# A change to a kernel

A Trainium2 kernel in Tile for eight cores. Each change is traced through the code before it is run; then its result is given, and at the end why.

## The inputs

From the reference program:

~~~python
D_MODEL = 2048
BATCH = 1
SEQ = 256
DEPTH = 1
CHUNK = 64
Q_BLOCK = 128
N_BRANCH = 3
D_RNN = D_MODEL // 2
N_RNN_BLOCKS = 8
RNN_BLOCK = D_RNN // N_RNN_BLOCKS
CONV_WIDTH = 4
LRU_C = 8.0
N_HEADS = 8
HEAD_DIM = 128
D_ATTN = N_HEADS * HEAD_DIM
D_POOL = D_MODEL // 2
POOL_WINDOWS = (2, 4, 8, 16)
N_POOL_GROUPS = 4
POOL_GROUP = D_POOL // N_POOL_GROUPS
D_FF = ((-(-8 * D_MODEL // 3) + 255) // 256) * 256
NORM_EPS = 1e-6
IN_SIZES = (D_RNN, D_RNN, D_ATTN, D_ATTN, D_ATTN, N_HEADS, D_POOL, N_BRANCH * D_MODEL)
D_IN = D_RNN * 2 + D_ATTN * 3 + N_HEADS + D_POOL + N_BRANCH * D_MODEL
kernel_name = "hybrid_rglru_fox_pool_block"
_drawn_inputs = setup_float32
def setup_float32(seed: int = 0) -> dict:
    key = jax.random.key(0)
    ks = jax.random.split(key, 24)
    f32 = jnp.float32
    nrm = lambda k, shape, s: jax.random.normal(k, shape, f32) * s
    a8 = jax.random.uniform(ks[10], (DEPTH, D_RNN), f32, 0.9, 0.999)
    a = a8 ** (1.0 / LRU_C)
    lru_lambda = jnp.log(a) - jnp.log1p(-a)
    return {
        "x": jax.random.normal(ks[0], (BATCH, SEQ, D_MODEL), f32),
        "g_mix": 1.0 + nrm(ks[1], (DEPTH, D_MODEL), 0.05),
        "w_in": nrm(ks[2], (DEPTH, D_MODEL, D_IN), D_MODEL ** -0.5),
        "b_forget": jax.random.uniform(ks[3], (DEPTH, N_HEADS), f32, 1.0, 4.0),
        "conv_w": nrm(ks[4], (DEPTH, CONV_WIDTH, D_RNN), CONV_WIDTH ** -0.5),
        "conv_b": nrm(ks[5], (DEPTH, D_RNN), 0.02),
        "w_rg": nrm(ks[6], (DEPTH, N_RNN_BLOCKS, RNN_BLOCK, RNN_BLOCK), RNN_BLOCK ** -0.5),
        "b_rg": nrm(ks[7], (DEPTH, D_RNN), 0.02),
        "w_ig": nrm(ks[8], (DEPTH, N_RNN_BLOCKS, RNN_BLOCK, RNN_BLOCK), RNN_BLOCK ** -0.5),
        "b_ig": nrm(ks[9], (DEPTH, D_RNN), 0.02),
        "lru_lambda": lru_lambda,
        "w_pool": nrm(ks[11], (DEPTH, N_POOL_GROUPS, POOL_GROUP, POOL_GROUP), POOL_GROUP ** -0.5),
        "pool_scale": 1.0 + nrm(ks[12], (DEPTH, D_POOL), 0.1),
        "w_branch_rnn": nrm(ks[13], (DEPTH, D_RNN, D_MODEL), D_RNN ** -0.5),
        "w_branch_attn": nrm(ks[14], (DEPTH, D_ATTN, D_MODEL), D_ATTN ** -0.5),
        "w_branch_pool": nrm(ks[15], (DEPTH, D_POOL, D_MODEL), D_POOL ** -0.5),
        "w_out": nrm(ks[16], (DEPTH, D_MODEL, D_MODEL), D_MODEL ** -0.5),
        "g_ffn": 1.0 + nrm(ks[17], (DEPTH, D_MODEL), 0.05),
        "w_ffn_in": nrm(ks[18], (DEPTH, D_MODEL, 2 * D_FF), D_MODEL ** -0.5),
        "w_ffn_out": nrm(ks[19], (DEPTH, D_FF, D_MODEL), D_FF ** -0.5),
        "g_final": 1.0 + nrm(ks[20], (D_MODEL,), 0.05),
    }
def setup_float32(seed=0):
    import zlib
    import numpy as np
    out = dict(_drawn_inputs(seed))
    spreads = {}
    factors = {'b_rg': 63.911, 'b_ig': 40.289}
    for name, (base, spread) in spreads.items():
        noise = np.random.default_rng([zlib.crc32(name.encode()), seed]).standard_normal(out[name].shape)
        drawn = base * np.exp(spread * noise) if base else spread * noise
        out[name] = __import__('jax').numpy.asarray(drawn.astype(out[name].dtype))
    for name, factor in factors.items():
        out[name] = (out[name] * factor).astype(out[name].dtype)
    return out
def setup_inputs():
    return {k: jnp.asarray(v).astype(jnp.bfloat16) for k, v in setup_float32(0).items()}
~~~

## The kernel

This version passes the check below. Parts that the changes do not touch are left out, as marked.

~~~python
import concourse.bass as bass
from concourse import mybir
BF = mybir.dt.bfloat16
F32 = mybir.dt.float32
ALU = mybir.AluOpType
AF = mybir.ActivationFunctionType
AX = mybir.AxisListType
ENG = mybir.EngineType
CORES = ("core_a", "core_b", "hbm")
D, S, FF = 2048, 256, 5632
FPC = FF // 8
# ... lines 12 to 19 stand in the diff
        "conv_w": (None, None, CORES),
        "conv_b": (None, CORES),
        "w_rg": (None, CORES, None, None),
        "b_rg": (None, CORES),
        "w_ig": (None, CORES, None, None),
        "b_ig": (None, CORES),
        "lru_lambda": (None, CORES),
        "w_pool": (None, ("core_a", "core_b"), None, "hbm"),
        "pool_scale": (None, CORES),
        "w_branch_rnn": (None, None, CORES),
        "w_branch_attn": (None, None, CORES),
        "w_branch_pool": (None, None, CORES),
        "w_out": (None, None, CORES),
        "g_ffn": (None, CORES),
        "w_ffn_out": (None, CORES, None),
    }
def kernel(tc, ins, outs):
    nc = tc.nc
    out = outs[0]
    pid_sp = nc.sync.partition_id()
    pid_dve = nc.vector.partition_id()
# ... lines 41 to 47 stand in the diff
            return ps.tile(shape, dt, name=name, tag="mm")
        def PQ(shape, name, dt=F32):
# ... lines 50 to 73 stand in the diff
            big.append(i)
        x = ins["x"][0].rearrange("(h p) d -> p h d", p=128)
# ... lines 76 to 137 stand in the diff
        maskn = st([128, 128], BF, "maskn")
        nc.gpsimd.memset(maskn[:], 0.0)
        nc.gpsimd.affine_select(out=maskn[:], in_=maskn[:], pattern=[[-1, 128]], compare_op=ALU.is_ge,
                                fill=-1e30, base=0, channel_multiplier=1)
        tmt = st([128, 256], F32, "tmt")
        nc.gpsimd.iota(tmt[:], pattern=[[1, 256]], base=0, channel_multiplier=-1, allow_small_or_imprecise_dtypes=True)
        tp1 = st([128, 256], F32, "tp1")
        nc.gpsimd.iota(tp1[:], pattern=[[1, 256]], base=1, channel_multiplier=0, allow_small_or_imprecise_dtypes=True)
        sp1 = st([128, 1], F32, "sp1")
        nc.gpsimd.iota(sp1[:], pattern=[[1, 1]], base=1, channel_multiplier=1, allow_small_or_imprecise_dtypes=True)
        wtab = st([128, 8], F32, "wtab")
        for g, w in enumerate((2.0, 4.0, 8.0, 16.0)):
            nc.gpsimd.memset(wtab[:, 2 * g:2 * g + 2], w)
        wsel = st([128, 1], F32, "wsel")
        nc.vector.tensor_copy(wsel[:], wtab[:, bass.ds(pid_dve, 1)])
        nwsel = st([128, 1], F32, "nwsel")
        nc.vector.tensor_scalar(out=nwsel[:], in0=wsel[:], scalar1=-1.0, scalar2=None, op0=ALU.mult)
# ... lines 155 to 159 left out
        nc.vector.scalar_tensor_tensor(out=band[:], in0=tmt[:], scalar=wsel[:], in1=band[:], op0=ALU.is_lt, op1=ALU.mult)
# ... lines 161 to 167 left out
        nc.vector.scalar_tensor_tensor(out=B1[:], in0=ident[:], scalar=nwsel[:], in1=band[:, 0:128],
                                       op0=ALU.mult, op1=ALU.add)
        vp = PQ([128, NROW], "vp", BF)
        nc.tensor.transpose(vp[:], vec[:], identb[0:NROW, 0:NROW])
        cst = st([128, NROW], F32, "cst")
        nc.vector.tensor_copy(cst[:], vp[:])
        def cc1(i):
            return cst[:, i:i + 1]
# ... lines 176 to 178 left out
        nc.scalar.activation(tn(0), cc1(R_LAM), AF.Abs)
        nc.scalar.activation(tn(1), tn(0), AF.Exp, scale=-1.0)
        nc.vector.tensor_scalar(out=tn(2), in0=tn(1), scalar1=1.0, scalar2=None, op0=ALU.add)
        nc.scalar.activation(tn(3), tn(2), AF.Ln)
        nc.vector.tensor_scalar(out=tn(4), in0=tn(2), scalar1=-1.0, scalar2=None, op0=ALU.add)
        nc.vector.tensor_scalar(out=tn(5), in0=tn(4), scalar1=0.0, scalar2=None, op0=ALU.is_equal)
        nc.vector.tensor_tensor(out=tn(4), in0=tn(4), in1=tn(5), op=ALU.add)
        nc.vector.reciprocal(tn(4), tn(4))
        nc.vector.scalar_tensor_tensor(out=tn(3), in0=tn(3), scalar=tn(4), in1=tn(5), op0=ALU.mult, op1=ALU.add)
        nc.vector.tensor_tensor(out=tn(3), in0=tn(3), in1=tn(1), op=ALU.mult)
        nc.vector.tensor_scalar(out=tn(6), in0=cc1(R_LAM), scalar1=0.0, scalar2=None, op0=ALU.min)
        nc.vector.tensor_tensor(out=tn(6), in0=tn(6), in1=tn(3), op=ALU.subtract)
        nc.vector.tensor_scalar(out=tn(7), in0=tn(6), scalar1=4.0, scalar2=None, op0=ALU.mult)
        nc.vector.tensor_scalar(out=tn(8), in0=tn(6), scalar1=-2.0, scalar2=None, op0=ALU.mult)
# ... lines 193 to 240 stand in the diff
        nc.scalar.copy(rx[:, 3:], p_rx[:])
        u = st([128, S], F32, "u")
        nc.vector.tensor_scalar(out=u[:], in0=rx[:, 0:S], scalar1=cc1(R_CW), scalar2=cc1(R_CB), op0=ALU.mult, op1=ALU.add)
        for k in range(1, 4):
            nc.vector.scalar_tensor_tensor(out=u[:], in0=rx[:, k:k + S], scalar=cc1(R_CW + k), in1=u[:],
                                           op0=ALU.mult, op1=ALU.add)
        ub = st([128, S], BF, "ub")
        nc.vector.tensor_copy(ub[:], u[:])
        p_ry = proj(w_ry, 0, "p_ry")
        p_ri = PQ([128, 2, S], "p_ri")
        nc.tensor.matmul(p_ri[:, 0, :], wrg[:], ub[:], start=True, stop=True)
        nc.tensor.matmul(p_ri[:, 1, :], wig[:], ub[:], start=True, stop=True)
        tr = st([128, S], F32, "tr", "tmt")
        ti = st([128, S], F32, "ti", "tp1")
        nc.scalar.activation(tr[:], p_ri[:, 0, :], AF.Tanh, bias=hbr, scale=0.5)
        nc.scalar.activation(ti[:], p_ri[:, 1, :], AF.Tanh, bias=hbi, scale=0.5)
        aa = st([128, S], F32, "aa", "band")
        nc.scalar.activation(aa[:], tr[:], AF.Exp, bias=ls4, scale=ls4)
        th = st([128, S], F32, "th")
        nc.scalar.activation(th[:], tr[:], AF.Tanh, bias=lsm2, scale=lsm2)
        iu = st([128, S], F32, "iu")
        nc.vector.scalar_tensor_tensor(out=iu[:], in0=ti[:], scalar=1.0, in1=u[:], op0=ALU.add, op1=ALU.mult)
        nc.vector.tensor_scalar(out=th[:], in0=th[:], scalar1=2.0 ** -60, scalar2=None, op0=ALU.max)
        ry = st([128, S], F32, "ry")
        nc.scalar.copy(ry[:], p_ry[:])
        g1 = st([128, S], F32, "g1")
        nc.gpsimd.tensor_tensor(out=g1[:], in0=ry[:], in1=ry[:], op=ALU.mult)
        nc.gpsimd.tensor_scalar(out=g1[:], in0=g1[:], scalar1=0.044715, scalar2=1.0, op0=ALU.mult, op1=ALU.add)
# ... lines 269 to 274 stand in the diff
        nc.scalar.activation(l0[:], th[:], AF.Ln)
        nc.vector.scalar_tensor_tensor(out=l0[:], in0=l0[:], scalar=0.5, in1=l1[:], op0=ALU.mult, op1=ALU.subtract)
        nc.scalar.activation(l0[:], l0[:], AF.Exp)
# ... lines 278 to 296 stand in the diff
        nc.vector.tensor_scalar(out=fl[:], in0=p_f[:], scalar1=bf32[:], scalar2=None, op0=ALU.add)
        fa = st([128, 2], F32, "fa")
        nc.scalar.activation(fa[:], fl[:], AF.Abs)
        nc.scalar.activation(fa[:], fa[:], AF.Exp, scale=-1.0)
        nc.scalar.activation(fa[:], fa[:], AF.Ln, bias=1.0)
        nc.vector.tensor_scalar(out=fl[:], in0=fl[:], scalar1=-1.0, scalar2=0.0, op0=ALU.mult, op1=ALU.max)
        nc.vector.tensor_tensor(out=fl[:], in0=fl[:], in1=fa[:], op=ALU.add)
        nls = st([128, 2, 128], F32, "nls")
        for h in range(2):
# ... lines 306 to 316 stand in the diff
        for h in range(2):
            nk = h + 1
            sc = PQ([128, nk, 128], f"sc{h}")
            for kb in range(nk):
                nc.tensor.matmul(sc[:, kb, :], qT[:, h * 128:(h + 1) * 128], kT[:, kb * 128:(kb + 1) * 128], start=True, stop=False)
                for j in range(kb):
                    nc.tensor.matmul(sc[:, kb, :], nls[:, j, :], ones[:], start=False, stop=False)
                nc.tensor.matmul(sc[:, kb, :], nls[:, kb, :], tri[:], start=False, stop=(kb != h))
                if kb == h:
                    nc.tensor.matmul(sc[:, kb, :], identb[:], maskn[:], start=False, stop=True)
            nc.vector.tensor_reduce(out=mx[:, h:h + 1], in_=sc[:], axis=AX.XY, op=ALU.max, negate=True)
            pr = prob[:, h:h + nk, :]
# ... lines 329 to 496 stand in the diff
~~~

## The check

Each version is built for the chip and then run in the instruction-level simulator with its race detector on. The run must end, and the outputs must be finite and agree with the reference within bounds. A version can fail by a data race, a semaphore race, a deadlock, NaN or inf, wrong values, a read of memory that it has not written, or a refusal by the build. The simulator fills memory that was never written with NaN and refuses most reads of bytes that still belong to an earlier tile. Tile gives a tile its slot at its first write; tiles of one tag take their slots in the order in which the code first writes them, while other ready work may be reordered; a deadlock over slots is found when the kernel is built.

## Change 1, to the kernel above

~~~diff
--- before.py
+++ after.py
@@ -12,8 +12,8 @@
 KB = D // 128
 EPS = 1e-6
 OFF_RX, OFF_RY, OFF_Q, OFF_K, OFF_V, OFF_F, OFF_P, OFF_G = 0, 1024, 2048, 3072, 4096, 5120, 5128, 6152
-R_GMIX, R_CW, R_CB, R_BR, R_BI, R_LAM, R_PS, R_GF = 0, 16, 20, 21, 22, 23, 24, 25
-NROW = 27
+R_CW, R_CB, R_BR, R_BI, R_LAM, R_PS, R_GF = 0, 4, 5, 6, 7, 8, 9
+NROW = 11
 def input_shard_spec():
     return {
         "b_forget": (None, CORES),
@@ -41,7 +41,7 @@
     from contextlib import ExitStack
     with ExitStack() as es:
         sb = es.enter_context(tc.sbuf_pool(name="sb", bufs=1))
-        wk = es.enter_context(tc.sbuf_pool(name="wk", bufs=3))
+        wk = es.enter_context(tc.sbuf_pool(name="wk", bufs=2))
         ps = es.enter_context(tc.psum_pool(name="ps", bufs=5))
         pq = es.enter_context(tc.psum_pool(name="pq", bufs=3))
         def PS(shape, name, dt=F32):
@@ -50,24 +50,30 @@
             return pq.tile(shape, dt, name=name, tag="sm")
         def st(shape, dt, name, tag=None):
             return sb.tile(shape, dt, name=name, tag=tag or name)
+        es.enter_context(tc.manual_schedule(engines={ENG.PE}))
+        G4 = [(0, 64), (64, 64), (128, 64), (192, 64)]
+        GI = [(0, 64), (64, 64), (128, 128)]
+        GO = [(0, 128), (128, 64), (192, 64)]
         ysrc = [st([128, S], BF, f"ysrc{b}") for b in range(3)]
         yall = [st([128, 8, S], BF, f"yall{b}") for b in range(3)]
-        msrc = [st([128, 2, 128], BF, f"msrc{h}") for h in range(2)]
-        mall = [st([128, 8, 2, 128], BF, f"mall{h}") for h in range(2)]
-        XW = 129
-        xsrc = [st([128, XW], F32, f"xsrc{h}") for h in range(2)]
-        xall = [st([128, 8, XW], F32, f"xall{h}") for h in range(2)]
-        rsrc = st([128, 8, 2, 2, 16], BF, "rsrc")
-        rall = st([128, 8, 2, 2, 16], BF, "rall")
-        pall = [st([128, 8, 16, 16], BF, f"pall{h}") for h in range(2)]
-        fsrc = [st([128, 256], BF, f"fsrc{h}") for h in range(2)]
-        fall = [st([128, 8, 256], BF, f"fall{h}") for h in range(2)]
-        shared = yall + mall + xall + [rall] + pall + fall
-        xt = st([128, 2, D], BF, "xt", "xt")
+        msrc = [st([128, 2, n], BF, f"msrc{i}") for i, (t0, n) in enumerate(G4)]
+        mall = [st([128, 8, 2, n], BF, f"mall{i}") for i, (t0, n) in enumerate(G4)]
+        xsrc = [st([128, n + 1], F32, f"xsrc{i}") for i, (t0, n) in enumerate(G4)]
+        xall = [st([128, 8, n + 1], F32, f"xall{i}") for i, (t0, n) in enumerate(G4)]
+        rsrc = [st([128, 8, 2, n // 8], BF, f"rsrc{i}") for i, (t0, n) in enumerate(GO)]
+        rall = [st([128, 8, 2, n // 8], BF, f"rall{i}") for i, (t0, n) in enumerate(GO)]
+        pall = [st([128, 8, 16, n // 8], BF, f"pall{i}") for i, (t0, n) in enumerate(GO)]
+        fsrc = [st([n, 256], BF, f"fsrc{i}") for i, (t0, n) in enumerate(GO)]
+        fall = [st([n, 8, 256], BF, f"fall{i}") for i, (t0, n) in enumerate(GO)]
+        shared = yall + mall + xall + rall + pall + fall
+        xh = st([128, 2, 2, D], BF, "xh", "a1")
+        xt, hn = xh[:, 0], xh[:, 1]
         big = []
-        def load(t, src):
+        def load(t, src, pace=True):
             i = nc.sync.dma_start(out=t, in_=src)
-            if len(big) >= 7:
+            if not pace:
+                return
+            if len(big) >= 8:
                 tc.add_manual_dep(i.ins, big[-3].ins.name,
                                   mybir.DependencyInfo(mybir.DependencyClass.Sync, mybir.DependencyReason.DATA),
                                   reason="pace")
@@ -76,62 +82,101 @@
         for h in range(2):
             load(xt[:, h, :], x[:, h, :])
         w_in = ins["w_in"][0].rearrange("(k p) c -> p k c", p=128)
-        vec = st([NROW, 128], BF, "vec")
-        small = nc.gpsimd
-        small.dma_start(out=vec[R_GMIX:R_GMIX + 16, :], in_=ins["g_mix"][0].rearrange("(k p) -> k p", p=128))
-        small.dma_start(out=vec[R_CW:R_CW + 4, :], in_=ins["conv_w"][0])
-        for r, n in ((R_CB, "conv_b"), (R_BR, "b_rg"), (R_BI, "b_ig"), (R_LAM, "lru_lambda"), (R_PS, "pool_scale")):
-            small.dma_start(out=vec[r:r + 1, :], in_=ins[n][:])
-        small.dma_start(out=vec[R_GF:R_GF + 2, :], in_=ins["g_ffn"][0].rearrange("(k p) -> k p", p=128))
-        bfg = st([128, 1], BF, "bfg")
-        small.dma_start(out=bfg[:], in_=ins["b_forget"][0].partition_broadcast(128))
-        gfin = st([128, 256], BF, "gfin")
-        gf2 = ins["g_final"][:].rearrange("(k f) -> k f", k=8)
-        for k in range(8):
-            small.dma_start(out=gfin[k * 16:(k + 1) * 16, :], in_=gf2[k].partition_broadcast(16))
-        def w_cols(name, off, width, stride):
-            t = st([128, KB, width], BF, name)
+        gmv = st([16, 128], BF, "gmv")
+        nc.scalar.dma_start(out=gmv[:], in_=ins["g_mix"][0].rearrange("(k p) -> k p", p=128))
+        def w_cols(name, off, width, stride, t=None):
+            if t is None:
+                t = st([128, KB, width], BF, name)
             load(t[:], w_in[:, :, bass.ds(pid_sp * stride + off, width)])
             return t
         w_rx = w_cols("w_rx", OFF_RX, 128, 128)
+        vec = st([NROW, 128], BF, "vec")
+        load(vec[R_CW:R_CW + 4, :], ins["conv_w"][0], False)
+        for r, n in ((R_CB, "conv_b"), (R_BR, "b_rg"), (R_BI, "b_ig"), (R_LAM, "lru_lambda"), (R_PS, "pool_scale")):
+            load(vec[r:r + 1, :], ins[n][:], False)
+        load(vec[R_GF:R_GF + 2, :], ins["g_ffn"][0].rearrange("(k p) -> k p", p=128), False)
         wrg = st([128, 128], BF, "wrg")
         wig = st([128, 128], BF, "wig")
-        load(wrg[:], ins["w_rg"][0, 0])
-        load(wig[:], ins["w_ig"][0, 0])
+        load(wrg[:], ins["w_rg"][0, 0], False)
+        load(wig[:], ins["w_ig"][0, 0], False)
         w_ry = w_cols("w_ry", OFF_RY, 128, 128)
+        w_g = st([128, 3, KB, 256], BF, "w_g", "a2")
+        w_cols("", OFF_G, 256, 256, w_g[:, 0])
         w_k = w_cols("w_k", OFF_K, 128, 128)
         w_q = w_cols("w_q", OFF_Q, 128, 128)
         w_f = st([128, KB, 1], BF, "w_f")
-        load(w_f[:], w_in[:, :, bass.ds(pid_sp + OFF_F, 1)])
+        load(w_f[:], w_in[:, :, bass.ds(pid_sp + OFF_F, 1)], False)
+        bfg = st([128, 1], BF, "bfg")
+        load(bfg[:], ins["b_forget"][0].partition_broadcast(128), False)
         w_v = w_cols("w_v", OFF_V, 128, 128)
+        w_cols("", OFF_G + D, 256, 256, w_g[:, 1])
         w_p = st([128, KB, 256], BF, "w_p")
         load(w_p[:], w_in[:, :, bass.ds((pid_sp // 2) * 256 + OFF_P, 256)])
         w_pl = st([128, 2, 128], BF, "w_pl")
-        load(w_pl[:], ins["w_pool"][0, 0].rearrange("(k p) c -> p k c", p=128))
-        w_g = [w_cols(f"w_g{b}", OFF_G + b * D, 256, 256) for b in range(3)]
+        load(w_pl[:], ins["w_pool"][0, 0].rearrange("(k p) c -> p k c", p=128), False)
+        w_cols("", OFF_G + 2 * D, 256, 256, w_g[:, 2])
         wb = []
-        for n in ("w_branch_rnn", "w_branch_pool", "w_branch_attn"):
+        for n in ("w_branch_rnn", "w_branch_attn", "w_branch_pool"):
             t = st([128, 8, 256], BF, n)
             load(t[:], ins[n][0].rearrange("(k p) c -> p k c", p=128))
             wb.append(t)
         wo = st([128, KB, 256], BF, "wo")
-        load(wo[:], ins["w_out"][0].rearrange("(k p) c -> p k c", p=128))
+        wov = ins["w_out"][0].rearrange("(k p) c -> p k c", p=128)
+        for k in range(0, KB, 8):
+            load(wo[:, k:k + 8, :], wov[:, k:k + 8, :])
         xo = st([128, 2, 256], BF, "xo")
-        load(xo[:], x[:, :, bass.ds(pid_sp * 256, 256)])
-        w_fi = ins["w_ffn_in"][0].rearrange("(k p) c -> p k c", p=128)
+        load(xo[:], x[:, :, bass.ds(pid_sp * 256, 256)], False)
+        gfin = {}
+        def load_gfin(n):
+            t8 = n // 8
+            t = st([8 * t8, 256], BF, f"gfin{n}")
+            gf2 = ins["g_final"][:].rearrange("(k f) -> k f", k=8)
+            for k in range(8):
+                nc.gpsimd.dma_start(out=t[k * t8:(k + 1) * t8, :], in_=gf2[k].partition_broadcast(t8))
+            gfin[n] = t
+        onesq = st([128, 128], BF, "onesq")
+        nc.gpsimd.memset(onesq[:], 1.0)
+        onesb = onesq[:, 0:1]
+        identb = st([128, 128], BF, "identb")
+        nc.gpsimd.affine_select(out=identb[:], in_=onesq[:], pattern=[[-1, 128]], compare_op=ALU.is_equal,
+                                fill=0.0, base=0, channel_multiplier=1)
+        neghalf = st([128, 2], F32, "neghalf")
+        nc.gpsimd.memset(neghalf[:], -0.5)
         ones = st([128, 128], F32, "ones")
         nc.gpsimd.memset(ones[:], 1.0)
-        onesb = st([128, 1], BF, "onesb")
-        nc.gpsimd.memset(onesb[:], 1.0)
         ident = st([128, 128], F32, "ident")
         nc.gpsimd.affine_select(out=ident[:], in_=ones[:], pattern=[[-1, 128]], compare_op=ALU.is_equal,
                                 fill=0.0, base=0, channel_multiplier=1)
-        identb = st([128, 128], BF, "identb")
-        nc.vector.tensor_copy(identb[:], ident[:])
-        onesq = st([128, 128], BF, "onesq")
-        nc.gpsimd.memset(onesq[:], 1.0)
-        m16 = st([128, 16], F32, "m16")
-        nc.vector.tensor_reduce(out=m16[:], in_=ident[:].rearrange("p (k t) -> p t k", t=16), axis=AX.X, op=ALU.add)
+        vp = PQ([128, 16], "vp", BF)
+        nc.tensor.transpose(vp[:], gmv[:], identb[0:16, 0:16])
+        gmx = st([128, 16], F32, "gmx")
+        nc.vector.tensor_copy(gmx[:], vp[:])
+        ss = st([128, 4], F32, "ss")
+        junk = st([128, D], BF, "junk")
+        HD = D // 2
+        for h in range(2):
+            nc.scalar.activation(junk[:, 0:HD], xt[:, h, 0:HD], AF.Square, accum_out=ss[:, h:h + 1])
+            nc.vector.scalar_tensor_tensor(out=junk[:, HD:D], in0=xt[:, h, HD:D], scalar=1.0, in1=xt[:, h, HD:D],
+                                           op0=ALU.mult, op1=ALU.mult, accum_out=ss[:, 2 + h:3 + h])
+            nc.vector.tensor_tensor(out=ss[:, h:h + 1], in0=ss[:, h:h + 1], in1=ss[:, 2 + h:3 + h], op=ALU.add)
+            nc.vector.tensor_scalar(out=ss[:, h:h + 1], in0=ss[:, h:h + 1], scalar1=1.0 / D, scalar2=EPS,
+                                    op0=ALU.mult, op1=ALU.add)
+            nc.gpsimd.tensor_tensor(out=ss[:, h:h + 1], in0=ss[:, h:h + 1], in1=neghalf[:, 0:1], op=ALU.pow)
+            nc.vector.tensor_scalar(out=hn[:, h, :], in0=xt[:, h, :], scalar1=ss[:, h:h + 1], scalar2=None, op0=ALU.mult)
+        hT = st([128, KB, S], BF, "hT")
+        for q4 in range(4):
+            pt = PS([128, 4, S], "pt", BF)
+            for h in range(2):
+                for kk in range(4):
+                    k = q4 * 4 + kk
+                    nc.tensor.transpose(pt[:, kk, h * 128:(h + 1) * 128], hn[:, h, k * 128:(k + 1) * 128], identb[:])
+            if q4 % 2 == 0:
+                nc.vector.tensor_tensor(out=hT[:, q4 * 4:q4 * 4 + 4, :], in0=pt[:],
+                                        in1=gmx[:, q4 * 4:q4 * 4 + 4].unsqueeze(2).to_broadcast([128, 4, S]), op=ALU.mult)
+            else:
+                for kk in range(4):
+                    k = q4 * 4 + kk
+                    nc.scalar.activation(hT[:, k, :], pt[:, kk, :], AF.Copy, scale=gmx[:, k:k + 1])
         tri = st([128, 128], F32, "tri")
         nc.gpsimd.affine_select(out=tri[:], in_=ones[:], pattern=[[1, 128]], compare_op=ALU.is_ge,
                                 fill=0.0, base=0, channel_multiplier=-1)
@@ -193,48 +238,29 @@
         nc.vector.tensor_scalar(out=tn(9), in0=cc1(R_BR), scalar1=0.5, scalar2=None, op0=ALU.mult)
         nc.vector.tensor_scalar(out=tn(10), in0=cc1(R_BI), scalar1=0.5, scalar2=None, op0=ALU.mult)
         ls4, lsm2, hbr, hbi = tn(7), tn(8), tn(9), tn(10)
-        hn = st([128, 2, D], BF, "hn")
-        ss = st([128, 2], F32, "ss")
-        junk = st([128, D], BF, "junk")
-        epsd = st([128, 1], F32, "epsd")
-        nc.gpsimd.memset(epsd[:], EPS)
-        neghalf = st([128, 1], F32, "neghalf")
-        nc.gpsimd.memset(neghalf[:], -0.5)
-        for h in range(2):
-            nc.scalar.activation(junk[:], xt[:, h, :], AF.Square, accum_out=ss[:, h:h + 1])
-            nc.vector.tensor_scalar(out=ss[:, h:h + 1], in0=ss[:, h:h + 1], scalar1=1.0 / D, scalar2=EPS,
-                                    op0=ALU.mult, op1=ALU.add)
-            nc.gpsimd.tensor_tensor(out=ss[:, h:h + 1], in0=ss[:, h:h + 1], in1=neghalf[:], op=ALU.pow)
-            nc.vector.tensor_scalar(out=hn[:, h, :], in0=xt[:, h, :], scalar1=ss[:, h:h + 1], scalar2=None, op0=ALU.mult)
-        hT = st([128, KB, S], BF, "hT")
-        for q4 in range(4):
-            pt = PS([128, 4, S], "pt", BF)
-            for kk in range(4):
-                for h in range(2):
-                    k = q4 * 4 + kk
-                    nc.tensor.transpose(pt[:, kk, h * 128:(h + 1) * 128], hn[:, h, k * 128:(k + 1) * 128], identb[:])
-            if q4 % 2 == 0:
-                nc.vector.tensor_tensor(out=hT[:, q4 * 4:q4 * 4 + 4, :], in0=pt[:],
-                                        in1=cst[:, q4 * 4:q4 * 4 + 4].unsqueeze(2).to_broadcast([128, 4, S]), op=ALU.mult)
-            else:
-                for kk in range(4):
-                    k = q4 * 4 + kk
-                    nc.scalar.activation(hT[:, k, :], pt[:, kk, :], AF.Copy, scale=cc1(k))
         def proj(w, a, name):
             p = PS([128, S], name)
             for k in range(KB):
                 nc.tensor.matmul(p[:], w[:, k, a:a + 128], hT[:, k, :], start=(k == 0), stop=(k == KB - 1))
             return p
-        cc = es.enter_context(tc.collective(replica_groups=[list(range(8))], shared_outs=[t[:] for t in shared], sems=14))
-        semi = iter(range(14))
+        NSEM = 3 + 4 + 4 + 1 + 3 + 3 + 2
+        cc = es.enter_context(tc.collective(replica_groups=[list(range(8))], shared_outs=[t[:] for t in shared], sems=NSEM))
+        semi = iter(range(NSEM))
         def gather(dst, src, pat="R p f -> S p R f"):
             s = cc.sems[next(semi)]
-            n = cc.remote_dma_broadcast_einops(dst, src, remote_sem=s, repeat=pat)
+            cc.remote_dma_broadcast_einops(dst, src, remote_sem=s, repeat=pat)
             cc.wait_inc(s, 16, acquire=[dst])
-        def a2a(dst, src, pat):
+        def a2a(dst, src, pat="R p S f -> S p R f"):
             s = cc.sems[next(semi)]
             cc.remote_dma_broadcast_einops(dst, src, remote_sem=s, rearrange=pat)
             cc.wait_inc(s, 16, acquire=[dst])
+        gt = st([128, 2, 3, S], BF, "gt")
+        def gate(b, j):
+            p_g = proj(w_g[:, b], j * 128, "p_g")
+            nc.scalar.activation(gt[:, j, b, :], p_g[:], AF.Tanh, scale=0.5)
+        def tokmajor(w, width, p, h, ks):
+            for k in ks:
+                nc.tensor.matmul(p, hT[:, k, h * 128:(h + 1) * 128], w[:, k, 0:width], start=(k == 0), stop=(k == KB - 1))
         p_rx = proj(w_rx, 0, "p_rx")
         rx = st([128, 3 + S], F32, "rx")
         nc.vector.memset(rx[:, 0:3], 0.0)
@@ -269,6 +295,8 @@
         nc.gpsimd.tensor_tensor(out=g1[:], in0=g1[:], in1=ry[:], op=ALU.mult)
         nc.scalar.activation(g1[:], g1[:], AF.Tanh, scale=0.7978845608028654)
         nc.vector.scalar_tensor_tensor(out=g1[:], in0=g1[:], scalar=1.0, in1=ry[:], op0=ALU.add, op1=ALU.mult)
+        gate(0, 0)
+        gate(0, 1)
         l1 = st([128, S], F32, "l1")
         nc.scalar.activation(l1[:], th[:], AF.Ln, bias=1.0)
         l0 = st([128, S], F32, "l0")
@@ -278,19 +306,17 @@
         nc.vector.tensor_tensor(out=iu[:], in0=iu[:], in1=l0[:], op=ALU.mult)
         hh = st([128, S], F32, "hh")
         nc.vector.tensor_tensor_scan(hh[:], aa[:], iu[:], 0.0, ALU.mult, ALU.add)
-        nc.vector.scalar_tensor_tensor(out=ysrc[0][:], in0=g1[:], scalar=0.5, in1=hh[:], op0=ALU.mult, op1=ALU.mult)
+        nc.vector.scalar_tensor_tensor(out=ysrc[0][:], in0=g1[:], scalar=0.25, in1=hh[:], op0=ALU.mult, op1=ALU.mult)
         gather(yall[0][:], ysrc[0][:])
         p_k = proj(w_k, 0, "p_k")
         kT = st([128, S], BF, "kT")
-        nc.scalar.copy(kT[:], p_k[:])
+        nc.vector.tensor_copy(kT[:], p_k[:])
         p_q = proj(w_q, 0, "p_q")
         qT = st([128, S], BF, "qT")
-        nc.scalar.mul(qT[:], p_q[:], 128.0 ** -0.5)
+        nc.vector.tensor_scalar(out=qT[:], in0=p_q[:], scalar1=128.0 ** -0.5, scalar2=None, op0=ALU.mult)
         p_f = PQ([128, 2], "p_f")
         for h in range(2):
-            for k in range(KB):
-                nc.tensor.matmul(p_f[:, h:h + 1], hT[:, k, h * 128:(h + 1) * 128], w_f[:, k, :],
-                                 start=(k == 0), stop=(k == KB - 1))
+            tokmajor(w_f, 1, p_f[:, h:h + 1], h, range(KB))
         bf32 = st([128, 1], F32, "bf32")
         nc.vector.tensor_copy(bf32[:], bfg[:])
         fl = st([128, 2], F32, "fl")
@@ -306,11 +332,10 @@
             nc.vector.tensor_scalar(out=nls[:, h, :], in0=ones[:], scalar1=fl[:, h:h + 1], scalar2=None, op0=ALU.mult)
         p_v = PS([128, 2, 128], "p_v")
         for h in range(2):
-            for k in range(KB):
-                nc.tensor.matmul(p_v[:, h, :], hT[:, k, h * 128:(h + 1) * 128], w_v[:, k, :],
-                                 start=(k == 0), stop=(k == KB - 1))
+            tokmajor(w_v, 128, p_v[:, h, :], h, range(KB))
         vt = st([128, 2, 128], BF, "vt")
-        nc.scalar.copy(vt[:], p_v[:])
+        nc.vector.tensor_copy(vt[:], p_v[:])
+        gate(1, 0)
         prob = st([128, 3, 128], BF, "prob")
         mx = st([128, 2], F32, "mx")
         rs = st([128, 2], F32, "rs")
@@ -329,168 +354,219 @@
             nc.scalar.activation(pr, sc[:], AF.Exp, bias=mx[:, h:h + 1], accum_out=rs[:, h:h + 1])
             nc.vector.reciprocal(rs[:, h:h + 1], rs[:, h:h + 1])
             nc.vector.tensor_scalar(out=pr, in0=pr, scalar1=rs[:, h:h + 1], scalar2=None, op0=ALU.mult)
-        ptp = PQ([128, 3, 128], "ptp", BF)
-        for i in range(3):
-            nc.tensor.transpose(ptp[:, i, :], prob[:, i, :], identb[:])
-        pT = st([128, 3, 128], BF, "pT")
-        nc.vector.tensor_copy(pT[:], ptp[:])
+        gate(1, 1)
+        p_ps = []
+        for h in range(2):
+            p_p = PS([128, 256], "p_p")
+            tokmajor(w_p, 256, p_p[:], h, range(KB))
+            p_ps.append(p_p)
+            if h == 0:
+                ptp = PQ([128, 3, 128], "ptp", BF)
+                for i in range(3):
+                    nc.tensor.transpose(ptp[:, i, :], prob[:, i, :], identb[:])
+                pT = st([128, 3, 128], BF, "pT")
+                nc.vector.tensor_copy(pT[:], ptp[:])
         p_o = PQ([128, S], "p_o")
         nc.tensor.matmul(p_o[:, 0:128], vt[:, 0, :], pT[:, 0, :], start=True, stop=True)
         nc.tensor.matmul(p_o[:, 128:256], vt[:, 0, :], pT[:, 1, :], start=True, stop=False)
         nc.tensor.matmul(p_o[:, 128:256], vt[:, 1, :], pT[:, 2, :], start=False, stop=True)
-        nc.vector.tensor_copy(ysrc[2][:], p_o[:])
-        gather(yall[2][:], ysrc[2][:])
+        nc.vector.tensor_scalar(out=ysrc[1][:], in0=p_o[:], scalar1=0.5, scalar2=None, op0=ALU.mult)
+        gather(yall[1][:], ysrc[1][:])
         ut = st([128, 2, 256], BF, "ut")
         for h in range(2):
-            p_p = PS([128, 256], "p_p")
-            for k in range(KB):
-                nc.tensor.matmul(p_p[:], hT[:, k, h * 128:(h + 1) * 128], w_p[:, k, :], start=(k == 0), stop=(k == KB - 1))
-            nc.scalar.copy(ut[:, h, :], p_p[:])
+            nc.scalar.copy(ut[:, h, :], p_ps[h][:])
+        gate(2, 0)
         pooled = st([128, 2, S], BF, "pooled")
         for c in range(2):
             pw = PQ([128, S], "pw")
             nc.tensor.matmul(pw[:], ut[:, 0, c * 128:(c + 1) * 128], B0[:], start=True, stop=False)
             nc.tensor.matmul(pw[:, 128:256], ut[:, 1, c * 128:(c + 1) * 128], B1[:], start=False, stop=True)
             nc.vector.tensor_tensor(out=pooled[:, c, :], in0=pw[:], in1=icnt[:], op=ALU.mult)
+        p_g = PS([128, S], "p_g")
+        for k in range(8):
+            nc.tensor.matmul(p_g[:], w_g[:, 2, k, 128:256], hT[:, k, :], start=(k == 0), stop=False)
         p_yc = PQ([128, S], "p_yc")
         for c in range(2):
             nc.tensor.matmul(p_yc[:], w_pl[:, c, :], pooled[:, c, :], start=(c == 0), stop=(c == 1))
-        nc.vector.tensor_scalar(out=ysrc[1][:], in0=p_yc[:], scalar1=cc1(R_PS), scalar2=None, op0=ALU.mult)
-        gather(yall[1][:], ysrc[1][:])
-        gt = st([128, 2, 3, S], BF, "gt")
-        for bi, b in enumerate((0, 2, 1)):
-            for j in range(2):
-                p_g = proj(w_g[b], j * 128, "p_g")
-                nc.scalar.activation(gt[:, j, bi, :], p_g[:], AF.Tanh, scale=0.5)
-        wfi = []
-        for i, (a, b) in enumerate(((0, 256), (256, 512), (512, 704))):
-            tags = (("w_g0", "w_p"), ("w_g1", "w_g2"), ("xt", "hn"))[i]
-            pair = []
-            for gu in range(2):
-                t = st([128, KB, b - a], BF, f"wfi{i}{gu}", tags[gu])
-                load(t[:], w_fi[:, :, bass.ds(pid_sp * FPC + gu * FF + a, b - a)])
-                pair.append(t)
-            wfi.append(pair)
-        for h in range(2):
-            t0, t1 = h * 128, (h + 1) * 128
-            for j in range(2):
-                pb = PS([128, 3, 128], "pb")
-                for bi in range(3):
+        nc.vector.tensor_scalar(out=ysrc[2][:], in0=p_yc[:], scalar1=cc1(R_PS), scalar2=0.5, op0=ALU.mult, op1=ALU.mult)
+        gather(yall[2][:], ysrc[2][:])
+        for k in range(8, KB):
+            nc.tensor.matmul(p_g[:], w_g[:, 2, k, 128:256], hT[:, k, :], start=False, stop=(k == KB - 1))
+        nc.scalar.activation(gt[:, 1, 2, :], p_g[:], AF.Tanh, scale=0.5)
+        w_fi = ins["w_ffn_in"][0].rearrange("(k p) (g c) -> p k g c", p=128, g=2)
+        wA = st([128, KB, 2, 256], BF, "wA", "a1")
+        wB = st([128, KB, 2, 448], BF, "wB", "a2")
+        for wt_, a, n in ((wA, 0, 256), (wB, 256, 448)):
+            for k in range(0, KB, 4):
+                for gu in range(2):
+                    load(wt_[:, k:k + 4, gu, :], w_fi[:, k:k + 4, gu, bass.ds(pid_sp * FPC + a, n)])
+        for i, (t0, n) in enumerate(G4):
+            pb = PS([128, 2, 3, n], "pb")
+            for b in range(3):
+                for j in range(2):
                     for k in range(8):
-                        nc.tensor.matmul(pb[:, bi, :], wb[bi][:, k, j * 128:(j + 1) * 128], yall[bi][:, k, t0:t1],
+                        nc.tensor.matmul(pb[:, j, b, :], wb[b][:, k, j * 128:(j + 1) * 128], yall[b][:, k, t0:t0 + n],
                                          start=(k == 0), stop=(k == 7))
-                m3 = wk.tile([128, 3, 128], F32, name="m3")
-                nc.vector.scalar_tensor_tensor(out=m3[:], in0=gt[:, j, :, t0:t1], scalar=1.0, in1=pb[:], op0=ALU.add, op1=ALU.mult)
-                nc.vector.tensor_tensor(out=m3[:, 0, :], in0=m3[:, 0, :], in1=m3[:, 1, :], op=ALU.add)
-                nc.vector.tensor_tensor(out=m3[:, 0, :], in0=m3[:, 0, :], in1=m3[:, 2, :], op=ALU.add)
-                nc.scalar.mul(msrc[h][:, j, :], m3[:, 0, :], 0.5)
-            gather(mall[h][:], msrc[h][:], "R p j f -> S p R j f")
+            m3 = wk.tile([128, 2, 3, n], F32, name="m3")
+            nc.vector.scalar_tensor_tensor(out=m3[:].rearrange("p j b t -> p (j b) t"),
+                                           in0=gt[:, :, :, t0:t0 + n].rearrange("p j b t -> p (j b) t"), scalar=1.0,
+                                           in1=pb[:].rearrange("p j b t -> p (j b) t"), op0=ALU.add, op1=ALU.mult)
+            nc.vector.tensor_tensor(out=m3[:, :, 0, :], in0=m3[:, :, 0, :], in1=m3[:, :, 1, :], op=ALU.add)
+            nc.vector.tensor_tensor(out=msrc[i][:], in0=m3[:, :, 0, :], in1=m3[:, :, 2, :], op=ALU.add)
+            gather(mall[i][:], msrc[i][:], "R p j f -> S p R j f")
         wfo = []
         for k, tg in enumerate(("w_rx", "w_ry", "w_k", "w_q", "w_v", "w_branch_attn")):
             t = st([128, D], BF, f"wfo{k}", tg)
             if k < 5:
                 load(t[:], ins["w_ffn_out"][0, k * 128:(k + 1) * 128, :])
             else:
+                nc.gpsimd.memset(t[0:64, :], 0.0)
                 load(t[64:128, :], ins["w_ffn_out"][0, 640:704, :])
             wfo.append(t)
-        for h in range(2):
-            t0, t1 = h * 128, (h + 1) * 128
-            px = PS([128, 2, 128], "px")
+        for i, (t0, n) in enumerate(G4):
+            px = PS([128, 2, n], "px")
+            h, o = t0 // 128, t0 % 128
             for j in range(2):
+                nc.tensor.matmul(px[:, j, :], xo[:, h, j * 128:(j + 1) * 128], identb[:, o:o + n], start=True, stop=False)
                 for k in range(KB):
-                    nc.tensor.matmul(px[:, j, :], wo[:, k, j * 128:(j + 1) * 128], mall[h][:, k // 2, k % 2, :],
-                                     start=(k == 0), stop=False)
-                nc.tensor.matmul(px[:, j, :], xo[:, h, j * 128:(j + 1) * 128], identb[:], start=False, stop=True)
-            sq = wk.tile([128, 2, 128], BF, name="sq")
+                    nc.tensor.matmul(px[:, j, :], wo[:, k, j * 128:(j + 1) * 128], mall[i][:, k // 2, k % 2, :],
+                                     start=False, stop=(k == KB - 1))
+            sq = wk.tile([128, 2, n], BF, name="sq")
             nc.scalar.activation(sq[:], px[:], AF.Square)
             for j in range(2):
-                nc.vector.tensor_scalar(out=xsrc[h][:, j * 64:(j + 1) * 64].bitcast(BF), in0=px[:, j, :], scalar1=cc1(R_GF + j),
-                                        scalar2=None, op0=ALU.mult)
+                nc.vector.tensor_scalar(out=xsrc[i][:, j * n // 2:(j + 1) * n // 2].bitcast(BF), in0=px[:, j, :],
+                                        scalar1=cc1(R_GF + j), scalar2=None, op0=ALU.mult)
             p_s = PQ([128, 1], "p_s")
             for j in range(2):
-                nc.tensor.matmul(p_s[:], sq[:, j, :], onesb[:], start=(j == 0), stop=(j == 1))
-            nc.vector.tensor_copy(xsrc[h][:, 128:129], p_s[:])
-            gather(xall[h][:], xsrc[h][:])
-            for j in range(2):
-                nc.vector.tensor_copy(rsrc[:, :, h, j, :], px[:, j, :].rearrange("p (s t) -> p s t", s=8))
-        a2a(rall[:].rearrange("p r h j t -> p r (h j t)"), rsrc[:].rearrange("p s h j t -> p s (h j t)"), "R p S f -> S p R f")
-        wt = st([128, KB, 128], BF, "wt", "w_branch_pool")
-        nc.gpsimd.tensor_copy(wt[:, :, 0:64], wfi[2][0][:, :, 128:192])
-        nc.gpsimd.tensor_copy(wt[:, :, 64:128], wfi[2][1][:, :, 128:192])
-        act = [st([128, 6, 128], BF, f"act{h}") for h in range(2)]
-        for h in range(2):
-            r2 = wk.tile([128, 1], F32, name="r2")
-            nc.vector.tensor_reduce(out=r2[:], in_=xall[h][:, :, 128:129], axis=AX.XY, op=ALU.add)
-            nc.vector.tensor_scalar(out=r2[:], in0=r2[:], scalar1=1.0 / D, scalar2=EPS, op0=ALU.mult, op1=ALU.add)
-            nc.gpsimd.tensor_tensor(out=r2[:], in0=r2[:], in1=neghalf[:], op=ALU.pow)
-            dg = wk.tile([128, 128], F32, name="dg")
-            nc.vector.tensor_scalar(out=dg[:], in0=ident[:], scalar1=r2[:], scalar2=None, op0=ALU.mult)
-            p_r = PQ([128, 128], "p_r")
-            nc.tensor.matmul(p_r[:], ones[:], dg[:], start=True, stop=True)
-            rbc = wk.tile([128, 128], F32, name="rbc")
-            nc.vector.tensor_copy(rbc[:], p_r[:])
-            def xk(k):
-                return xall[h][:, k // 2, (k % 2) * 64:(k % 2 + 1) * 64].bitcast(BF)
-            for j in range(5):
-                pf = PS([128, 2, 128], "pf")
+                nc.tensor.matmul(p_s[0:n, :], sq[:, j, :], onesb, start=(j == 0), stop=(j == 1))
+            nc.vector.tensor_copy(xsrc[i][0:n, n:n + 1], p_s[0:n, :])
+            gather(xall[i][:], xsrc[i][:])
+            for gi, (s0, m) in enumerate(GO):
+                if s0 <= t0 < s0 + m:
+                    c0 = (t0 - s0) // (m // 8)
+                    c1 = c0 + n // (m // 8)
+                    nc.vector.tensor_copy(rsrc[gi][:, c0:c1, :, :].rearrange("p s j t -> p j s t"),
+                                          px[:].rearrange("p j (s t) -> p j s t", t=m // 8))
+                    if s0 + m == t0 + n:
+                        a2a(rall[gi][:].rearrange("p r j t -> p r (j t)"), rsrc[gi][:].rearrange("p s j t -> p s (j t)"))
+        wt = st([128, KB, 2, 64], BF, "wt", "w_branch_pool")
+        nc.gpsimd.tensor_copy(wt[:], wB[:, :, :, 384:448])
+        act = st([128, 6, S], BF, "act", "w_p")
+        nc.gpsimd.memset(act[0:64, 5, :], 0.0)
+        xdg = {}
+        for gi, (t0, n) in enumerate(GI):
+            parts = [(i, s0 - t0, m) for i, (s0, m) in enumerate(G4) if t0 <= s0 < t0 + n]
+            rbc = wk.tile([128, n], F32, name=f"rbc{n}")
+            p_r = PQ([128, n], "p_r")
+            for i, o, m in parts:
+                r2 = wk.tile([128, 1], F32, name="r2")
+                nc.vector.tensor_reduce(out=r2[0:m, :], in_=xall[i][0:m, :, m:m + 1], axis=AX.XY, op=ALU.add)
+                nc.vector.tensor_scalar(out=r2[0:m, :], in0=r2[0:m, :], scalar1=1.0 / D, scalar2=EPS, op0=ALU.mult, op1=ALU.add)
+                nc.gpsimd.tensor_tensor(out=r2[0:m, :], in0=r2[0:m, :], in1=neghalf[0:m, 0:1], op=ALU.pow)
+                dg = wk.tile([128, m], F32, name="dg")
+                nc.vector.tensor_scalar(out=dg[0:m, :], in0=ident[0:m, 0:m], scalar1=r2[0:m, :], scalar2=None, op0=ALU.mult)
+                xdg[(gi, i)] = dg
+            def xk(i, m, k):
+                return xall[i][:, k // 2, (k % 2) * (m // 2):(k % 2 + 1) * (m // 2)].bitcast(BF)
+            def rbcast():
+                for i, o, m in parts:
+                    nc.tensor.matmul(p_r[:, o:o + m], ones[0:m, :], xdg[(gi, i)][0:m, :], start=True, stop=True)
+                nc.vector.tensor_copy(rbc[:], p_r[:])
+            def finish(pf, j):
+                zt = wk.tile([128, 2, n], F32, name=f"zt{n}")
+                nc.vector.tensor_tensor(out=zt[:], in0=pf, in1=rbc[:].unsqueeze(1).to_broadcast([128, 2, n]), op=ALU.mult)
+                sg = wk.tile([128, n], F32, name=f"sg{n}")
+                nc.scalar.activation(sg[:], zt[:, 0, :], AF.Silu)
+                nc.vector.tensor_tensor(out=act[:, j, t0:t0 + n], in0=sg[:], in1=zt[:, 1, :], op=ALU.mult)
+            if gi == 0:
+                pfs = [PS([128, 2, n], "pf0"), PS([128, 2, n], "pf1")]
+                for kq in range(0, KB, 4):
+                    for j in range(2):
+                        for gu in range(2):
+                            for k in range(kq, kq + 4):
+                                nc.tensor.matmul(pfs[j][:, gu, :], wA[:, k, gu, j * 128:(j + 1) * 128], xk(0, n, k),
+                                                 start=(k == 0), stop=(k == KB - 1))
+                rbcast()
+                for j in range(2):
+                    finish(pfs[j][:], j)
+            for j in range(2 if gi == 0 else 0, 5):
+                pf = PS([128, 2, n], "pf")
+                w, jj = (wA, j) if j < 2 else (wB, j - 2)
                 for gu in range(2):
-                    w = wfi[j // 2][gu]
-                    for k in range(KB):
-                        nc.tensor.matmul(pf[:, gu, :], w[:, k, (j % 2) * 128:(j % 2 + 1) * 128], xk(k), start=(k == 0), stop=(k == KB - 1))
-                zt = wk.tile([128, 2, 128], F32, name="zt")
-                nc.vector.tensor_tensor(out=zt[:], in0=pf[:], in1=rbc[:].unsqueeze(1).to_broadcast([128, 2, 128]), op=ALU.mult)
-                sg = wk.tile([128, 128], F32, name="sg")
-                nc.scalar.activation(sg[:], zt[:, 0, :], AF.Silu)
-                nc.vector.tensor_tensor(out=act[h][:, j, :], in0=sg[:], in1=zt[:, 1, :], op=ALU.mult)
-            pf = PS([128, 128], "pf")
-            for k in range(KB):
-                nc.tensor.matmul(pf[:], wt[:, k, :], xk(k), start=(k == 0), stop=(k == KB - 1))
-            zt = wk.tile([128, 128], F32, name="ztt")
+                    for i, o, m in parts:
+                        for k in range(KB):
+                            nc.tensor.matmul(pf[:, gu, o:o + m], w[:, k, gu, jj * 128:(jj + 1) * 128], xk(i, m, k),
+                                             start=(k == 0), stop=(k == KB - 1))
+                if j == 0:
+                    rbcast()
+                finish(pf[:], j)
+            pf = PS([128, n], "pf")
+            for i, o, m in parts:
+                for k in range(KB):
+                    nc.tensor.matmul(pf[:, o:o + m], wt[:, k].rearrange("p g c -> p (g c)"), xk(i, m, k),
+                                     start=(k == 0), stop=(k == KB - 1))
+            zt = wk.tile([128, n], F32, name=f"ztt{n}")
             nc.vector.tensor_tensor(out=zt[:], in0=pf[:], in1=rbc[:], op=ALU.mult)
-            sg = wk.tile([128, 128], F32, name="sgt")
+            sg = wk.tile([128, n], F32, name=f"sgt{n}")
             nc.scalar.activation(sg[64:128, :], zt[0:64, :], AF.Silu)
-            nc.vector.tensor_tensor(out=act[h][64:128, 5, :], in0=sg[64:128, :], in1=zt[64:128, :], op=ALU.mult)
-        psrc = [st([128, 8, 16, 16], BF, f"psrc{h}", ("junk", "w_branch_rnn")[h]) for h in range(2)]
-        for h in range(2):
-            for c4 in range(4):
-                po = PS([128, 4, 128], "po")
-                for ci in range(4):
-                    c = c4 * 4 + ci
-                    for k in range(5):
-                        nc.tensor.matmul(po[:, ci, :], wfo[k][:, c * 128:(c + 1) * 128], act[h][:, k, :], start=(k == 0), stop=False)
-                    nc.tensor.matmul(po[:, ci, :], wfo[5][64:128, c * 128:(c + 1) * 128], act[h][64:128, 5, :], start=False, stop=True)
-                dst = psrc[h][:, :, c4 * 4:c4 * 4 + 4, :].rearrange("p s c t -> p c s t")
-                src = po[:].rearrange("p c (s t) -> p c s t", s=8)
-                if c4 % 2 == 0:
-                    nc.vector.tensor_copy(dst, src)
-                else:
-                    nc.scalar.copy(dst, src)
-            a2a(pall[h][:].rearrange("p r k t -> p r (k t)"), psrc[h][:].rearrange("p s k t -> p s (k t)"), "R p S f -> S p R f")
-        for h in range(2):
-            py = PQ([128, 16, 16], "py")
+            nc.vector.tensor_tensor(out=act[64:128, 5, t0:t0 + n], in0=sg[64:128, :], in1=zt[64:128, :], op=ALU.mult)
+        load_gfin(128)
+        load_gfin(64)
+        m16 = {}
+        for n in (128, 64):
+            m16[n] = st([n, n // 8], F32, f"m16_{n}")
+            nc.vector.tensor_reduce(out=m16[n][:], in_=ident[0:n, 0:n].rearrange("p (k t) -> p t k", t=n // 8), axis=AX.X, op=ALU.add)
+        psrc = [st([128, 8, 16, n // 8], BF, f"psrc{i}", ("junk", "w_branch_rnn", "wo")[i]) for i, (t0, n) in enumerate(GO)]
+        def ffn_out(gi):
+            t0, n = GO[gi]
+            nb = 512 // n
+            for c4 in range(0, 16, nb):
+                po = PS([128, nb, n], "po")
+                for ci in range(nb):
+                    c = c4 + ci
+                    for k in range(6):
+                        nc.tensor.matmul(po[:, ci, :], wfo[k][:, c * 128:(c + 1) * 128], act[:, k, t0:t0 + n], start=(k == 0), stop=(k == 5))
+                for e, (c0, c1) in enumerate(((0, nb // 2), (nb // 2, nb))):
+                    dst = psrc[gi][:, :, c4 + c0:c4 + c1, :].rearrange("p s c t -> p c s t")
+                    src = po[:, c0:c1, :].rearrange("p c (s t) -> p c s t", s=8)
+                    if e == 0:
+                        nc.vector.tensor_copy(dst, src)
+                    else:
+                        nc.scalar.copy(dst, src)
+            a2a(pall[gi][:].rearrange("p r k t -> p r (k t)"), psrc[gi][:].rearrange("p s k t -> p s (k t)"))
+        def final(gi):
+            t0, n = GO[gi]
+            t8 = n // 8
+            py = PQ([128, 16, t8], "py")
+            nc.tensor.matmul(py[:], identb[:], rall[gi][:], start=True, stop=False)
             for r in range(8):
-                nc.tensor.matmul(py[:], identb[:], pall[h][:, r], start=(r == 0), stop=False)
-            nc.tensor.matmul(py[:], identb[:], rall[:, :, h], start=False, stop=True)
-            yt = wk.tile([128, 2, 8, 16], BF, name="yt")
+                nc.tensor.matmul(py[:], identb[:], pall[gi][:, r], start=False, stop=(r == 7))
+            yt = wk.tile([128, 2, 8, t8], BF, name=f"yt{n}")
             pyv = py[:].rearrange("p (k a) t -> p a k t", a=2)
             nc.vector.tensor_copy(yt[:], pyv)
-            y2 = wk.tile([128, 2, 8, 16], BF, name="y2")
+            y2 = wk.tile([128, 2, 8, t8], BF, name=f"y2{n}")
             nc.scalar.activation(y2[:], pyv, AF.Square)
-            p_n = PQ([128, 16], "p_n")
+            pz = PQ([n, 2, 128], "pz", BF)
+            for a in range(2):
+                nc.tensor.transpose(pz[:, a, :], yt[:, a].rearrange("p k t -> p (k t)"), identb[:])
+            p_n = PQ([128, t8], "p_n")
             for k in range(16):
                 nc.tensor.matmul(p_n[:], onesq[:], y2[:, k // 8, k % 8, :], start=(k == 0), stop=(k == 15))
             rn = wk.tile([128, 1], F32, name="rn")
             rj = wk.tile([128, 16], F32, name="rj")
-            nc.vector.scalar_tensor_tensor(out=rj[:], in0=p_n[:], scalar=1.0 / D, in1=m16[:], op0=ALU.mult, op1=ALU.mult,
-                                           accum_out=rn[:])
-            nc.vector.tensor_scalar(out=rn[:], in0=rn[:], scalar1=EPS, scalar2=None, op0=ALU.add)
-            nc.gpsimd.tensor_tensor(out=rn[:], in0=rn[:], in1=neghalf[:], op=ALU.pow)
-            pz = PQ([128, 2, 128], "pz", BF)
-            for a in range(2):
-                nc.tensor.transpose(pz[:, a, :], yt[:, a].rearrange("p k t -> p (k t)"), identb[:])
-            nc.vector.scalar_tensor_tensor(out=fsrc[h][:], in0=pz[:].rearrange("p a f -> p (a f)"), scalar=rn[:], in1=gfin[:],
-                                           op0=ALU.mult, op1=ALU.mult)
-            gather(fall[h][:], fsrc[h][:])
-            ov = out[0, h * 128:(h + 1) * 128, :].rearrange("(r t) (k f) -> k t r f", r=8, k=8)
+            nc.vector.scalar_tensor_tensor(out=rj[0:n, 0:t8], in0=p_n[0:n, :], scalar=1.0 / D, in1=m16[n][:], op0=ALU.mult,
+                                           op1=ALU.mult, accum_out=rn[0:n, :])
+            nc.vector.tensor_scalar(out=rn[0:n, :], in0=rn[0:n, :], scalar1=EPS, scalar2=None, op0=ALU.add)
+            nc.gpsimd.tensor_tensor(out=rn[0:n, :], in0=rn[0:n, :], in1=neghalf[0:n, 0:1], op=ALU.pow)
+            nc.vector.scalar_tensor_tensor(out=fsrc[gi][:], in0=pz[:].rearrange("p a f -> p (a f)"), scalar=rn[0:n, :],
+                                           in1=gfin[n][:], op0=ALU.mult, op1=ALU.mult)
+            gather(fall[gi][:], fsrc[gi][:])
+            ov = out[0, t0:t0 + n, :].rearrange("(r t) (k f) -> k t r f", r=8, k=8)
             for k in range(8):
-                nc.sync.dma_start(out=ov[k], in_=fall[h][k * 16:(k + 1) * 16])
+                (nc.sync if k % 2 == 0 else nc.scalar).dma_start(out=ov[k], in_=fall[gi][k * t8:(k + 1) * t8])
+        ffn_out(0)
+        ffn_out(1)
+        final(0)
+        ffn_out(2)
+        final(1)
+        final(2)
~~~

### Trace

1. Hunks in order.
 - Constants: `R_*` rows shift, `NROW = 11`.
 - Pools: `wk` goes to 2 bufs; PE gets `manual_schedule`.
 - Tiles: token groups `G4`, `GI`, `GO`; `xsrc[i]` is `[128, n + 1]`; `xh` has tag `a1`.
 - Loads: `gmv` is separate, `w_g` is one tile on `a2`, `wb` is reordered, `gfin` loads late.
 - Norm and `hT` move up; the square is split between ScalarE and VectorE.
 - `NSEM`, `gate`, `tokmajor`; the rnn scale becomes 0.25.
 - Attention and pooling are reordered on PE; `p_g` is split around `p_yc`.
 - `wA` and `wB` reuse `a1` and `a2`; branch merge and out-projection run over `G4`.
 - The FFN runs over `GI`, with `pfs[0]` and `pfs[1]` interleaved by `kq`; the output runs over `GO`, with zeroed halves of `wfo[5]` and `act`.

2. Do the new row indices agree? The widths are 4 for `R_CW` (0..3), then 4, 5, 6, 7, 8, and two rows for `R_GF` (8+1=9, 10). That totals 11 = `NROW`. The old gains at rows 0..15 become `gmx`, transposed from `gmv` through `identb[0:16, 0:16]`. `identb` is now made by GpSimd from `onesq`, before the transpose. All rows of `vec` are loaded. Closed.

3. Do the semaphores suffice? Uses are 3 `yall` + 4 `mall` + 4 `xall` + 3 `rall` + 3 `pall` + 3 `fall` = 20. `NSEM` is 3+4+4+1+3+3+2 = 20. Each call takes its own semaphore with one wait of 16. The oddly split sum matches the uses.

4. Do branch order and scale survive? The old index 1 was pool with gate 2; now index 1 is attention with `OFF_G + D`, and `wb[1]` is `w_branch_attn`. `ysrc` carries 0.25, 0.5 and 0.5 where 0.5, 1 and 1 stood, replacing the removed `nc.scalar.mul(..., 0.5)`. The algebra is unchanged.

5. Do reused tags fit? `wA` needs 16·2·256·2 = 16384 bytes; `xh` is 2·2·2048·2 = 16384. `wB` needs 28672 against 24576 for `w_g`, so that slot grows. `act` needs 3072 in the 8192 of `w_p`; `wt` needs 4096 in `w_branch_pool`; `psrc[0]` needs 4096 in `junk`. `wfo[5]` needs 4096 in `w_branch_attn`, with rows 0..63 memset and 64..127 loaded. Each later tile's first write comes after the earlier tile's readers in code order. With PE in program order, `wB` waits for the second half of `p_g`, whose inputs do not need `wB`. No cycle appears.

6. Can PSUM slots lock under a fixed PE order? Five `mm` banks: two `p_p`, then `gate(2, 0)`, then the held `p_g` make at most four. `p_yc` uses `sm`. `p_ps` is drained by `ut` on ScalarE with no PE dependency. In `final`, `py`, `pz` and `p_n` are exactly three `sm` tiles; `py` is freed by `yt` and `y2`, neither of which needs a later PE step. Closed.

7. Who writes all of `xsrc[i]`? For n = 64, `nc.vector.tensor_copy(xsrc[i][0:n, n:n + 1], p_s[0:n, :])` writes rows 0..63 of column 64. `gather(xall[i][:], xsrc[i][:])` reads all 128 rows, so rows 64..127 of that column carry the NaN fill into `xall`. Is it used? `r2` reads `xall[i][0:m, :, m:m + 1]` with m = 64, so rows 0..63 only; `xk` reads columns 0..63. The NaN is copied but never enters arithmetic. It stays a possible complaint about a read of unwritten bytes, if a transfer alone counts.

8. Do the new matmul groups keep their sums? Take `px`: column block j=0 runs start to stop through `xo` and sixteen `wo` matmuls before j=1 starts. `pb`, `po` and `p_r` also finish one region before another starts. `py` is one group. `p_g` is alone in its bank while `p_yc` runs elsewhere. These close.

9. Now `pfs`. `PS([128, 2, n], "pf0")` with n = 64 is 2·64·4 = 512 bytes in one bank, gu=0 in columns 0..63 and gu=1 in 64..127. The loop is `for kq in range(0, KB, 4)`, then j, then gu, then `for k in range(kq, kq + 4)`, with `start=(k == 0)`. By hand for `pfs[0]`:
 - kq=0, gu=0: k=0 starts, k=1..3 add; columns 0..63 hold the sum over k=0..3, bits set.
 - kq=0, gu=1: k=0 has `start=True` in the same bank and all four quadrants. The Trainium skill's page on PSUM states that such a matmul clears the written bits of the whole 2 KiB bank on the quadrants written, not the data, and that a later matmul without the flag overwrites where the bit is clear. Bits of columns 0..63 are now clear.
 - kq=4, gu=0: k=4 has `start=False`, finds clear bits and overwrites; k=0..3 is lost. k=5..7 add.
 - kq=4, gu=1: its bits are set, so it adds.
 - kq=8 and kq=12: no start occurs; both regions add.
 At the end gu=1 holds k=0..15 and gu=0 holds only k=4..15. `pfs[1]` is the same in its own bank.

10. Does another line restore the lost part? `finish(pfs[j][:], j)` reads `pf` directly, multiplies by `rbc` and applies `Silu` to `zt[:, 0, :]`. Nothing re-adds k=0..3. So for tokens 0..63, on every core, 256 of 704 gate features lack four of sixteen contraction blocks. Missing a quarter of a sum of comparable terms is about half its rms, and it passes through `act` into `ffn_out(0)` for tokens 0..63. The values remain finite.

11. Other trips: gi=1 and gi=2 run `pf` with gu outside and all sixteen k inside, for each part, so every group finishes before the next start. The tail `pf` does the same. For gi=2, parts o=0 and o=64 are also sequential.

12. Space: the large buffers, `wB`'s slot and the smaller tiles come to about 205 KiB, below the usable 208 KiB; the fall of `wk` to two buffers helps.

13. Weighing: by the page's written-bits rule step 9 holds on every schedule, since PE order fixes the interleaving. Step 7 comes earlier in time but only moves unused NaN bytes, and the check as stated fills such bytes rather than refusing them. The forecast is a run that ends with finite outputs and wrong values in the first 64 tokens.

Verdict before the run: it gives wrong values (chance of passing: 6 in 100).

### Result

The version read memory that it had not written, or went out of bounds.

~~~text
concourse.bass_interp.WorkerFailure: Worker process crashed during simulation: 2 (exit code 1), 5 (exit code 1), 7 (exit code 1), 8 (exit code 1)
Worker 2 raised RuntimeError: Attempt to read data for sbuf tensor xsrc0_126 (id: 20) accessed memory that's partially uninitialized
(The other workers' errors are in this exception's `raised`, and on stderr.)
~~~

## Trying a fix

Step 7 found it: `xsrc0` is `xsrc[0]`; `gather` reads 128 rows, while column `n` has only rows 0 to 63 written, for all four `xsrc[i]`. The unused rows need defined values. Step 9's lost sums in `pfs` are mended by one start per bank.

~~~diff
--- before.py
+++ after.py
@@ -440,4 +440,5 @@
             for j in range(2):
                 nc.tensor.matmul(p_s[0:n, :], sq[:, j, :], onesb, start=(j == 0), stop=(j == 1))
+            nc.vector.memset(xsrc[i][n:128, n:n + 1], 0.0)
             nc.vector.tensor_copy(xsrc[i][0:n, n:n + 1], p_s[0:n, :])
             gather(xall[i][:], xsrc[i][:])
@@ -481,4 +482,7 @@
             if gi == 0:
                 pfs = [PS([128, 2, n], "pf0"), PS([128, 2, n], "pf1")]
+                for j in range(2):
+                    nc.tensor.matmul(pfs[j][:].rearrange("p g t -> p (g t)"), identb[0:64, :], wfo[5][0:64, 0:2 * n],
+                                     start=True, stop=False)
                 for kq in range(0, KB, 4):
                     for j in range(2):
@@ -486,5 +490,5 @@
                             for k in range(kq, kq + 4):
                                 nc.tensor.matmul(pfs[j][:, gu, :], wA[:, k, gu, j * 128:(j + 1) * 128], xk(0, n, k),
-                                                 start=(k == 0), stop=(k == KB - 1))
+                                                 start=False, stop=(gu == 1 and k == KB - 1))
                 rbcast()
                 for j in range(2):
~~~

The memset covers rows 64 to 127 of the last column, so every broadcast source is fully written. One matmul with the zero rows of `wfo[5]` starts each `pfs` bank and sets all its bits; the interleaved groups then only add. No slot or byte is added. The zero matmul waits for a memset whose slot is freed by earlier PE work, so no cycle is expected. A further hidden fault or a race remains the main risk. Chance of passing: 80 in 100.

The patched version passed the check.

The pass confirms that defined bytes in rows 64 to 127 end the refusal. The memset cures that fault and changes no value used. The two zero matmuls keep the `kq` interleave but add a wait on the memset of `wfo[5]`; no run tested them alone, and the patched version was not run on a chip. They do not set "all its bits", only those of 128 of the bank's 512 columns, which the groups use.

## Why change 1 failed

The deciding rule comes from the message: a push broadcast's source read counts as a read, whether or not the receiver uses the bytes. With `repeat=` the broadcast is a push of the whole source tile. A chip would only carry stale words that no arithmetic touches. Before the change the groups were 128 tokens wide, so `p_s` filled the whole column. For `pfs`, the rule is step 9's, from the Trainium skill's page on PSUM; no run isolated it.

The trace in hindsight. Step 7 found the exact bytes and the gather that reads them, then set them aside because "The NaN is copied but never enters arithmetic". Step 13 then held that the check "fills such bytes rather than refusing them". That was assumed: the listed failures include a read of memory that the version has not written, and a whole-tile gather is such a read. It is certain on every schedule and precedes the FFN, so it had to be ranked before step 9. Step 13's forecast of a run that ends with finite outputs is false for the same reason.

Steps 9 and 10 describe a second fault by the written-bits rule, and the interleaving they recount is as printed. The patched version gives each `pfs` bank one start, before the interleaved groups. The failing run stopped before reaching those matmuls, so no run shows the wrong sums.

Step 6's slot counts around `p_g` and in `final` and step 3's total of 20 semaphores stand.

To carry over. When a tile keeps 128 partitions but a writer shrinks to `[0:n]`, compare the written region with every whole-tile read, transfers included, whether or not the receiver uses the extra bytes. Where k blocks of two accumulation groups are interleaved, check that the groups lie in different PSUM banks or quadrants, or that only the first matmul issued there has a start and only the last a stop.
